# A change to a kernel

A Trainium2 kernel in Tile. Each change is traced through the code before it is run; then its result is given, and at the end why.

## The inputs

From the reference program:

~~~python
D_MODEL = 1024
BATCH = 1
SEQ = 2048
DEPTH = 1
DEC_BATCH = 1
DEC_SEQ = 512
PAST_LEN = 128
GRID_W = 64
Q_BLOCK = 128
ROPE_THETA = 10000.0
EPS = 1e-6
A_HEADS = 8
A_KV_HEADS = 2
A_HEAD_DIM = 64
A_WIDTH = A_HEADS * A_HEAD_DIM
B_HEADS = 8
B_NOPE = 64
B_ROPE = 32
B_V = 64
B_Q_RANK = 384
B_KV_RANK = 256
B_WIDTH = B_HEADS * B_V
IN_SIZES = (A_HEADS * A_HEAD_DIM, A_KV_HEADS * A_HEAD_DIM, A_KV_HEADS * A_HEAD_DIM, A_WIDTH,
            B_Q_RANK, B_KV_RANK, B_ROPE, B_WIDTH, D_MODEL, D_MODEL)
IN_WIDTH = sum(IN_SIZES)
kernel_name = 'hybrid_gqa_mla_encoder'
_drawn_inputs = setup_inputs
def setup_inputs(seed: int = 0) -> dict:
    key = jax.random.key(seed)
    ks = jax.random.split(key, 20)
    f32 = jnp.float32
    def nrm(k, shape, s):
        return jax.random.normal(k, shape, f32) * s
    def gain(k, d):
        return 1.0 + 0.02 * jax.random.normal(k, (DEPTH, d), f32)
    return {
        'x_prompt': jax.random.normal(ks[0], (BATCH, SEQ, D_MODEL), f32),
        'x_sample': jax.random.normal(ks[1], (DEC_BATCH, DEC_SEQ, D_MODEL), f32),
        'c_prompt': jax.random.normal(ks[2], (BATCH, D_MODEL), f32),
        'c_sample': jax.random.normal(ks[3], (DEC_BATCH, D_MODEL), f32),
        'ada_w': nrm(ks[4], (DEPTH, D_MODEL, 3 * D_MODEL), 0.2 * D_MODEL ** -0.5),
        'ada_b': nrm(ks[5], (DEPTH, 3 * D_MODEL), 0.02),
        'pre_norm_g': gain(ks[6], D_MODEL),
        'post_norm_g': gain(ks[7], D_MODEL),
        'w_in': nrm(ks[8], (DEPTH, D_MODEL, IN_WIDTH), D_MODEL ** -0.5),
        'a_q_norm_g': gain(ks[9], A_HEAD_DIM),
        'a_k_norm_g': gain(ks[10], A_HEAD_DIM),
        'b_q_norm_g': gain(ks[11], B_Q_RANK),
        'b_q_up': nrm(ks[12], (DEPTH, B_Q_RANK, B_HEADS * (B_NOPE + B_ROPE)), B_Q_RANK ** -0.5),
        'b_kv_norm_g': gain(ks[13], B_KV_RANK),
        'b_kv_up': nrm(ks[14], (DEPTH, B_KV_RANK, B_HEADS * (B_NOPE + B_V)), B_KV_RANK ** -0.5),
        'a_out': nrm(ks[15], (DEPTH, A_WIDTH, D_MODEL), A_WIDTH ** -0.5),
        'b_out': nrm(ks[16], (DEPTH, B_WIDTH, D_MODEL), B_WIDTH ** -0.5),
        'w_o': nrm(ks[17], (DEPTH, D_MODEL, D_MODEL), D_MODEL ** -0.5),
    }
def setup_inputs(seed=0):
    import zlib
    import numpy as np
    out = dict(_drawn_inputs(seed))
    spreads = {}
    factors = {'pre_norm_g': 8.0,
     'post_norm_g': 8.0,
     'a_q_norm_g': 8.0,
     'a_k_norm_g': 8.0,
     'b_q_norm_g': 8.0,
     'b_kv_norm_g': 8.0}
    for name, (base, spread) in spreads.items():
        noise = np.random.default_rng([zlib.crc32(name.encode()), seed]).standard_normal(out[name].shape)
        drawn = base * np.exp(spread * noise) if base else spread * noise
        out[name] = jnp.asarray(drawn.astype(out[name].dtype))
    for name, factor in factors.items():
        out[name] = (out[name] * factor).astype(out[name].dtype)
    return out
~~~

## The kernel

This version passes the check below. Parts that the changes do not touch are left out, as marked.

~~~python
import numpy as np
import concourse.bass as bass
import concourse.tile as tile
from concourse import mybir
from concourse.masks import make_identity
F32 = mybir.dt.float32
F32R = mybir.dt.float32r
AF = mybir.ActivationFunctionType
ALU = mybir.AluOpType
AX = mybir.AxisListType
PSUM = bass.MemoryType.PSUM
DRAM = bass.MemoryType.DRAM
P = 128
D = 1024
KD = D // P
NP_TOK = 2048
NS_TOK = 512
NTOK = NP_TOK + NS_TOK
CH = 512
NCH = NTOK // CH
EPS = 1e-6
SC_A = 64 ** -0.5
SC_B = 96 ** -0.5
C_AQ, C_AG, C_BQ, C_BKV, C_BG = 0, 768, 1280, 1664, 1952
def emit(tc, x_prompt, x_sample, c_prompt, c_sample, ada_w, ada_b, pre_g, post_g, w_in,
# ... lines 26 to 29 left out
    def nm(s):
        uid[0] += 1
        return f"{s}_{uid[0]}"
    def dma(out, in_):
        nc.sync.dma_start(out=out, in_=in_)
    def x_rows(t0, n):
        if t0 < NP_TOK:
            return x_prompt[0, t0:t0 + n, :]
        return x_sample[0, t0 - NP_TOK:t0 - NP_TOK + n, :]
    def y_rows(t0, n):
        if t0 < NP_TOK:
            return y_prompt[0, t0:t0 + n, :]
        return y_sample[0, t0 - NP_TOK:t0 - NP_TOK + n, :]
    def f32(ap):
        return ap.bitcast(F32)
    def split(src, h, l):
        nc.scalar.copy(out=h, in_=src)
        nc.vector.tensor_tensor(out=l, in0=src, in1=f32(h), op=ALU.subtract)
    def rstd(pool, ss, n, width):
        r = pool.tile([P, width], F32, tag="rs", name=nm("rs"), bufs=4)
        nc.gpsimd.tensor_scalar(out=r, in0=ss, scalar1=1.0 / n, scalar2=EPS, op0=ALU.mult, op1=ALU.add)
        r2 = pool.tile([P, width], F32, tag="rs2", name=nm("rs2"), bufs=4)
        nc.gpsimd.tensor_tensor(out=r2, in0=r, in1=mhalf[:, 0:width], op=ALU.pow)
        return r2
    def rope(pool, ps3, cc, ss, H, d, r, out3):
        hf = d // 2
        t1 = pool.tile([P, H, d], F32, tag="rp1", name=nm("rp1"), bufs=2)
        t2 = pool.tile([P, H, d], F32, tag="rp2", name=nm("rp2"), bufs=2)
        def bc(a, w):
            return a.unsqueeze(1).to_broadcast([P, H, w])
# ... lines 60 to 62 left out
        if r is None:
            nc.vector.tensor_tensor(out=out3, in0=t1, in1=t2, op=ALU.add)
        else:
            nc.vector.tensor_tensor(out=t1, in0=t1, in1=t2, op=ALU.add)
            nc.vector.tensor_tensor(out=out3, in0=t1, in1=r.unsqueeze(2).to_broadcast([P, H, d]), op=ALU.mult)
    dram_cm = tc.tile_pool(name="dram", bufs=1, space=DRAM)
    const_cm = tc.tile_pool(name="const", bufs=1)
    with dram_cm as dram, const_cm as const:
        def dt(name, *shape):
            return dram.tile(list(shape), F32, name=name)
        aq_s = [dt(f"aq{s}", 4, P, NTOK) for s in "hl"]
        ak_s = [dt(f"ak{s}", P, NTOK) for s in "hl"]
        va_s = dt("va", NTOK, 2, P)
        lq_s = [dt(f"lq{s}", 3, P, NTOK) for s in "hl"]
        lk_s = [dt(f"lk{s}", 2, P, NTOK) for s in "hl"]
        kr_s = [dt(f"kr{s}", 32, NTOK) for s in "hl"]
        bqn_s = [dt(f"bqn{s}", 4, P, NTOK) for s in "hl"]
        bqr_s = [dt(f"bqr{s}", 256, NTOK) for s in "hl"]
        bkn_s = [dt(f"bkn{s}", 4, P, NTOK) for s in "hl"]
        vb_s = dt("vb", NTOK, 8, P)
        g_s = [dt("ga", 4, P, NTOK), dt("gb", 4, P, NTOK)]
        m_s = [dt("ma", 8, P, NTOK), dt("mb", 8, P, NTOK)]
        o_s = [dt("oa", 4, P, NTOK), dt("ob", 4, P, NTOK)]
        sums = [dt("sa", NCH, 2, 8, CH), dt("sb", NCH, 2, 8, CH)]
        rsum = [dt("ra", NCH, 8, CH), dt("rb", NCH, 8, CH)]
        gp_s = dt("gps", 16, P)
        ident = const.tile([P, P], F32, name="ident")
        make_identity(nc, ident)
        mhalf = const.tile([P, 8], F32, name="mhalf")
        nc.gpsimd.memset(mhalf, -0.5)
        av = const.tile([P, 8, 2], F32, name="av")
        bv = const.tile([P, 8, 2], F32, name="bv")
        env = locals()
        h4 = in_proj(tc, nc, env)
        wt = attention(tc, nc, env, h4)
        tail(tc, nc, env, wt)
class Pool:
    def __init__(self, tc, name, side="left", space=None):
        kw = {"side": side} if space is None else {"space": space}
        self.cm = tc.tile_pool(name=name, bufs=1, reuse_waits="tile", **kw)
        self.pool = self.cm.__enter__()
    def tile(self, *a, **k):
        return self.pool.tile(*a, **k)
    def close(self):
        self.cm.__exit__(None, None, None)
UP_LAG = 8
UP_FILL = 48
LEAD = 7
BACK = 3
class NS:
    def __init__(self, d):
        self.__dict__.update(d)
def in_proj(tc, nc, env):
    e = NS(env)
    dma, nm, split, rope, f32 = e.dma, e.nm, e.split, e.rope, e.f32
    ip = Pool(tc, "ip", "left")
    hb = Pool(tc, "hb", "left")
    pp = Pool(tc, "ip_ps", space=PSUM)
    ha = Pool(tc, "ha", "right")
    xp = [Pool(tc, "xp", "right")]
    sp = [None]
    ada = Pool(tc, "ada", "right")
    def mm_bank():
        return pp.tile([P, CH], F32, tag="mm", name=nm("mm"), bufs=5)
    def tr_bank():
        return pp.tile([P, CH], F32, tag="tr", name=nm("tr"), bufs=3)
    xt = {}
    xbufs = [7]
    vec = ip.tile([56, P], F32, name="vec")
# ... lines 132 to 136 left out
    vps = tr_bank()
    nc.tensor.transpose(out=vps[:, 0:56], in_=vec, identity=e.ident[0:56, 0:56])
    vecT = ip.tile([P, 56], F32, name="vecT")
    nc.vector.tensor_copy(out=vecT, in_=vps[:, 0:56])
    cs = ip.tile([P, 16], F32, name="cs")
    nc.scalar.activation(out=cs, in_=vecT[:, 0:16], func=AF.Exp, scale=-1.0)
    nc.vector.tensor_scalar(out=cs, in0=cs, scalar1=1.0, scalar2=None, op0=ALU.add)
    nc.vector.reciprocal(out=cs, in_=cs)
    nc.vector.tensor_tensor(out=cs, in0=cs, in1=vecT[:, 0:16], op=ALU.mult)
    csv = cs.rearrange("p (g k) -> p k g", k=8)
    def ada_load(third, pool, tag, bufs, ks):
        out = []
        for k in ks:
            w = pool.tile([P, D], F32, tag=tag, name=nm("wada"), bufs=bufs)
            dma(w, e.ada_w[0, k * P:(k + 1) * P, third * D:(third + 1) * D])
            out.append(w)
        return out
    def ada_third(ws):
        mps = [mm_bank() for _ in range(2)]
        for k, w in enumerate(ws):
            for hf in range(2):
                nc.tensor.matmul(mps[hf][0:2, :], lhsT=csv[:, k, :], rhs=w[:, hf * CH:(hf + 1) * CH],
                                 start=(k == 0), stop=(k == KD - 1))
        row = ip.tile([2, D], F32, tag="mrow", name=nm("mrow"), bufs=1)
        for hf in range(2):
            nc.vector.tensor_copy(out=row[:, hf * CH:(hf + 1) * CH], in_=mps[hf][0:2, :])
        ps = tr_bank()
        for f in range(8):
            nc.tensor.transpose(out=ps[:, 2 * f:2 * f + 2], in_=row[:, f * P:(f + 1) * P], identity=e.ident[0:2, 0:2])
        return ps[:, 0:16].rearrange("p (f g) -> p f g", g=2)
    def bvec(i):
        return vecT[:, i:i + 8].unsqueeze(2).to_broadcast([P, 8, 2])
    def load_w(c0, n):
        out = []
        for kh in range(2):
            raw = ip.tile([P, 4, 384], F32, tag="wraw", name=nm("wraw"), bufs=2)
            dma(raw[:, :, 0:n], e.w_in[0, kh * 512:(kh + 1) * 512, c0:c0 + n].rearrange("(k p) n -> p k n", p=P))
            h = ip.tile([P, 4, 384], F32R, tag="wh", name=nm("wh"), bufs=4)
            l = ip.tile([P, 4, 384], F32R, tag="wl", name=nm("wl"), bufs=4)
            nc.scalar.copy(out=h[:, :, 0:n], in_=raw[:, :, 0:n])
            nc.gpsimd.tensor_tensor(out=l[:, :, 0:n], in0=raw[:, :, 0:n], in1=f32(h[:, :, 0:n]), op=ALU.subtract)
            out.append((h, l))
        return out
    def load_xt(c, tt):
        t = xp[0].tile([P, D], F32, tag="x", name=nm("x"), bufs=xbufs[0])
        dma(t, e.x_rows(c * CH + tt * P, P))
        xt.setdefault(c, []).append(t)
    with tc.manual_schedule(engines={mybir.EngineType.SP}):
        for tt in range(2):
# ... lines 186 to 193 left out
    m1 = ada_third(w1)
    nc.vector.tensor_tensor(out=e.av, in0=m1, in1=bvec(40), op=ALU.add)
    nc.vector.tensor_scalar(out=e.av, in0=e.av, scalar1=1.0, scalar2=None, op0=ALU.add)
    nc.vector.tensor_tensor(out=e.av, in0=e.av, in1=bvec(16), op=ALU.mult)
    m0 = ada_third(w0)
    nc.vector.tensor_tensor(out=e.bv, in0=m0, in1=bvec(32), op=ALU.add)
    hts = {}
    def stat(c):
        for tt in range(len(xt.get(c, ())), 4):
            load_xt(c, tt)
        for t in xt[c]:
            ss = ip.tile([P, 2], F32, tag="ss2", name=nm("ss2"), bufs=4)
            for hf in range(2):
                junk = ip.tile([P, CH], F32, tag="junk", name=nm("junk"), bufs=1)
                nc.scalar.activation(out=junk, in_=t[:, hf * CH:(hf + 1) * CH], func=AF.Square,
                                     accum_out=ss[:, hf:hf + 1])
            nc.gpsimd.tensor_tensor(out=ss[:, 0:1], in0=ss[:, 0:1], in1=ss[:, 1:2], op=ALU.add)
            r = e.rstd(ip, ss[:, 0:1], D, 1)
            nc.vector.tensor_scalar(out=t, in0=t, scalar1=r, scalar2=None, op0=ALU.mult)
    def prep(c, first):
        g = 0 if c < 4 else 1
        tiles = xt.pop(c)
        pool = ha if first else hb
        hh = pool.tile([P, KD, CH], F32R, tag="hh", name=nm("hh"), bufs=1)
        hl = pool.tile([P, KD, CH], F32R, tag="hl", name=nm("hl"), bufs=1)
        for k in range(KD):
            ps = tr_bank()
            for tt in range(4):
                nc.tensor.transpose(out=ps[:, tt * P:(tt + 1) * P], in_=tiles[tt][:, k * P:(k + 1) * P],
                                    identity=e.ident)
            if k % 2:
# ... lines 225 to 231 left out
    gq = ip.tile([P, 64], F32, name="gq")
    gk = ip.tile([P, 64], F32, name="gk")
    dma(gq, e.aq_g[0].partition_broadcast(P))
    dma(gk, e.ak_g[0].partition_broadcast(P))
    gbq = ip.tile([P, 384], F32, name="gbq")
    gbk = ip.tile([P, 256], F32, name="gbk")
    dma(gbq, e.bq_g[0].partition_broadcast(P))
    dma(gbk, e.bkv_g[0].partition_broadcast(P))
    def make_table(c):
        ta = sp[0].tile([P, 4, P], F32, tag="ta", name=nm("ta"), bufs=1)
        dma(ta, e.tab_a[tok0(c):tok0(c) + CH, :].rearrange("(t p) d -> p t d", p=P))
        tb = sp[0].tile([P, 4, 256], F32, tag="tab", name=nm("tb"), bufs=2)
        def gb(g, a, b):
            return g[:, a:b].unsqueeze(1).to_broadcast([P, 4, b - a])
        for i, g in enumerate((gq, gk)):
            o = 128 * i
            nc.vector.tensor_tensor(out=tb[:, :, o:o + 64], in0=ta[:, :, 0:64], in1=gb(g, 0, 64), op=ALU.mult)
            nc.vector.tensor_tensor(out=tb[:, :, o + 64:o + 96], in0=ta[:, :, 64:96], in1=gb(g, 32, 64), op=ALU.mult)
            nc.vector.tensor_tensor(out=tb[:, :, o + 96:o + 128], in0=ta[:, :, 96:128], in1=gb(g, 0, 32), op=ALU.mult)
        tab[c] = tb
    def tm_mm(w, n, c, tt):
        ps = mm_bank()
        hh, hl = hts[c]
        i = 0
        for k in range(KD):
            wh, wl = (a[:, k % 4, 0:n] for a in w[k // 4])
            a = hh[:, k, tt * P:(tt + 1) * P]
            b = hl[:, k, tt * P:(tt + 1) * P]
            for lt, rt in ((a, wh), (a, wl), (b, wh)):
                nc.tensor.matmul(ps[:, 0:n], lhsT=lt, rhs=rt, start=(i == 0), stop=(i == 23))
                i += 1
        return ps
    def heads_stat(ps, H):
        sq = sp[0].tile([P, 384], F32, tag="sq", name=nm("sq"), bufs=2)
        nc.scalar.activation(out=sq[:, 0:H * 64], in_=ps[:, 0:H * 64], func=AF.Square)
        ss = sp[0].tile([P, 8], F32, tag="ss8", name=nm("ss8"), bufs=2)
        nc.vector.tensor_reduce(out=ss[:, 0:H], in_=sq[:, 0:H * 64].rearrange("p (h d) -> p h d", d=64),
                                axis=AX.X, op=ALU.add)
        return e.rstd(sp[0], ss[:, 0:H], 64, H)
    def rot_tile():
        return sp[0].tile([P, 384], F32, tag="rot", name=nm("rot"), bufs=5)
    def to_fm(tiles, c0, m, dst):
        ps = tr_bank()
        for tt in range(4):
            nc.tensor.transpose(out=ps[0:m, tt * P:(tt + 1) * P], in_=tiles[tt][:, c0:c0 + m], identity=e.ident)
        h = sp[0].tile([P, CH], F32R, tag="oh", name=nm("oh"), bufs=2)
        l = sp[0].tile([P, CH], F32R, tag="ol", name=nm("ol"), bufs=2)
        split(ps[0:m, :], h[0:m, :], l[0:m, :])
        dma(dst[0], f32(h[0:m, :]))
        dma(dst[1], f32(l[0:m, :]))
    tab = {}
    def tok0(c):
        return (c % 4) * CH
    def heads3(ap, d):
        return ap.rearrange("p (h d) -> p h d", d=d)
    def proc_a1(w, c):
        tb = tab[c]
        tiles = []
        for tt in range(4):
            ps = tm_mm(w, 384, c, tt)
            r = heads_stat(ps, 6)
            o = rot_tile()
            rope(sp[0], heads3(ps[:, 0:384], 64), tb[:, tt, 0:64], tb[:, tt, 64:128], 6, 64, r, heads3(o, 64))
            tiles.append(o)
        for hp in range(3):
            to_fm(tiles, hp * P, P, [s[hp, :, c * CH:(c + 1) * CH] for s in e.aq_s])
    def proc_a2(w, c):
        tb = tab.pop(c)
        tiles = []
        for tt in range(4):
# ... lines 302 to 308 left out
            v = sp[0].tile([P, 2, 2, 64], F32R, tag="va", name=nm("va"), bufs=2)
# ... lines 310 to 315 left out
    def lat_norm(ps, n, gain, out):
        sq = sp[0].tile([P, 384], F32, tag="sq", name=nm("sq"), bufs=2)
        ss = sp[0].tile([P, 1], F32, tag="ss1", name=nm("ss1"), bufs=4)
        nc.scalar.activation(out=sq[:, 0:n], in_=ps[:, 0:n], func=AF.Square, accum_out=ss)
        r = e.rstd(sp[0], ss, n, 1)
        nc.vector.scalar_tensor_tensor(out=out, in0=ps[:, 0:n], scalar=r, in1=gain, op0=ALU.mult, op1=ALU.mult)
    def proc_b1(w, c):
        tiles = []
        for tt in range(4):
            ps = tm_mm(w, 384, c, tt)
            o = rot_tile()
            lat_norm(ps, 384, gbq, o)
            tiles.append(o)
        for k in range(3):
            to_fm(tiles, k * P, P, [s[k, :, c * CH:(c + 1) * CH] for s in e.lq_s])
    def proc_b2(w, c):
        tb = sp[0].tile([P, 4, 64], F32, tag="tbb", name=nm("tbb"), bufs=2)
# ... lines 333 to 344 left out
    def gate_group(c0, n):
        def proc(w, c):
            for f in range(n // P):
                ps = mm_bank()
                for _ in gate_mm(nc, ps, hts[c], lambda k: [a[:, k % 4, f * P:(f + 1) * P] for a in w[k // 4]]):
                    pass
                g = ip.tile([P, CH], F32, tag="gt", name=nm("gt"), bufs=2)
                nc.scalar.activation(out=g, in_=ps, func=AF.Sigmoid)
                dst, silu = gate_dst(e, c0 + f * P)
                if silu:
                    nc.vector.tensor_tensor(out=g, in0=ps, in1=g, op=ALU.mult)
                dma(dst[:, c * CH:(c + 1) * CH], g)
                yield
        return proc
    def gate_vec():
        m2 = ada_third(ada_load(2, xp[0], "x", 7, range(KD)))
        gpf = ip.tile([P, 2, 8], F32, name="gpf")
        nc.vector.tensor_tensor(out=gpf.rearrange("p g f -> p f g"), in0=m2, in1=bvec(48), op=ALU.add)
        nc.vector.tensor_tensor(out=gpf, in0=gpf, in1=vecT[:, 24:32].unsqueeze(1).to_broadcast([P, 2, 8]),
                                op=ALU.mult)
        gps = tr_bank()
        nc.tensor.transpose(out=gps[0:16, 0:P], in_=gpf.rearrange("p g f -> p (g f)"), identity=e.ident)
        gpr = ip.tile([16, P], F32, name="gpr")
        nc.vector.tensor_copy(out=gpr, in_=gps[0:16, 0:P])
        dma(e.gp_s, gpr)
# ... lines 370 to 439 left out
    def rest(middle):
        with tc.manual_schedule(engines={mybir.EngineType.SP, mybir.EngineType.PE}):
            ups = up_proj(tc, nc, e, up, mm_bank, sets[-1], upws)
            next(ups)
            for _ in range(UP_FILL):
                next(filler)
            done = UP_FILL
            for n, _ in enumerate(ups):
                if n == 4:
                    middle()
                for _ in range(8):
                    next(filler)
                    done += 1
            while done % (3 * KD):
                next(filler)
                done += 1
        up.close()
        upw.close()
        pp.close()
        return done
    return ha, fl, filler, cur, rest
def gate_dst(e, col):
    if col < C_BG:
        return e.g_s[0][(col - C_AG) // P], True
    if col < C_BG + 512:
        return e.g_s[1][(col - C_BG) // P], True
    j = (col - C_BG - 512) // P
    return e.m_s[j // 8][j % 8], False
def gate_mm(nc, ps, ht, w):
    hh, hl = ht
    i = 0
    for k in range(KD):
        wh, wl = w(k)
        for lt, rt in ((wh, hh), (wh, hl), (wl, hh)):
            nc.tensor.matmul(ps, lhsT=lt, rhs=rt[:, k, :], start=(i == 0), stop=(i == 23))
            i += 1
            yield True
def late_gates(nc, e, fl, bank, ht):
    c = NCH - 1
    cols = [C_AG + i * P for i in range(4)] + [C_BG + i * P for i in range(20)]
    def load(col):
        h = fl.tile([P, KD, P], F32R, tag="h", name=e.nm("fh"), bufs=2)
        l = fl.tile([P, KD, P], F32R, tag="l", name=e.nm("fl"), bufs=2)
        for kh in range(2):
            ks = slice(4 * kh, 4 * kh + 4)
            raw = fl.tile([P, 4, P], F32, tag="raw", name=e.nm("raw"), bufs=2)
            e.dma(raw, e.w_in[0, kh * 512:(kh + 1) * 512, col:col + P].rearrange("(k p) n -> p k n", p=P))
            nc.scalar.copy(out=h[:, ks, :], in_=raw)
            nc.gpsimd.tensor_tensor(out=l[:, ks, :], in0=raw, in1=e.f32(h[:, ks, :]), op=ALU.subtract)
        return h, l
    ahead = [load(cols[0]), load(cols[1])]
    yield True
    for i, col in enumerate(cols):
        h, l = ahead.pop(0)
        ps = bank()
        for n, _ in enumerate(gate_mm(nc, ps, ht, lambda k: (h[:, k, :], l[:, k, :]))):
            if n == 23:
                g = fl.tile([P, CH], F32, tag="g", name=e.nm("fg"), bufs=1)
                nc.scalar.copy(out=g, in_=ps)
                e.dma(gate_dst(e, col)[0][:, c * CH:(c + 1) * CH], g)
                if i + 2 < len(cols):
                    ahead.append(load(cols[i + 2]))
            yield True
def up_weights(nc, e, pool, raws):
    out = []
    for name, nk, n in (("wqn", 3, CH), ("wqr", 3, 256), ("wkn", 2, CH), ("wkv", 2, CH)):
        out.append([pool.tile([P, nk, n], F32R, name=e.nm(f"{name}{s}")) for s in "hl"])
    wq_n, wq_r, wk_n, wk_v = out
    n = 0
    for src, nk, width, parts in ((e.b_kv_up, 2, 128, ((wk_n, 0, 64), (wk_v, 64, 128))),
                                  (e.b_q_up, 3, 96, ((wq_n, 0, 64), (wq_r, 64, 96)))):
        for k in range(nk):
            rp, tag = raws[n % len(raws)]
            n += 1
            raw = rp.tile([P, 8 * width], F32, tag=tag, name=e.nm("uraw"), bufs=1)
# ... lines 515 to 520 left out
def up_proj(tc, nc, e, up, bank, chunks, weights):
    dma, nm, split, rope, f32 = e.dma, e.nm, e.split, e.rope, e.f32
    wq_n, wq_r, wk_n, wk_v = weights
    def mm3(ps, nk, st, mv):
        i = 0
        for k in range(nk):
            for a, b in ((0, 0), (0, 1), (1, 0)):
                nc.tensor.matmul(ps, lhsT=st(a, k), rhs=mv(b, k), start=(i == 0), stop=(i == 3 * nk - 1))
                i += 1
    def out_fm(ps, dst):
        h = up.tile([P, CH], F32R, tag="uh", name=nm("uh"), bufs=2)
        l = up.tile([P, CH], F32R, tag="ul", name=nm("ul"), bufs=2)
        split(ps, h, l)
        dma(dst[0], f32(h))
        dma(dst[1], f32(l))
    def latents(src, nk, sl):
        t = [up.tile([P, nk, CH], F32R, tag=f"lat{s}", name=nm("lat"), bufs=1) for s in "hl"]
        for s in range(2):
            dma(f32(t[s]), src[s][:, :, sl].rearrange("k p t -> p k t"))
        return t
    for c in chunks:
# ... lines 542 to 545 left out
        for hp in range(4):
            fs = slice(hp * P, (hp + 1) * P)
            ps = bank()
            mm3(ps, 2, lambda a, k: wk_n[a][:, k, fs], lambda b, k: lk[b][:, k, :])
            out_fm(ps, [s[hp, :, sl] for s in e.bkn_s])
            yield True
        for tt in range(4):
            ts = slice(tt * P, (tt + 1) * P)
            ps = bank()
            mm3(ps, 2, lambda a, k: lk[a][:, k, ts], lambda b, k: wk_v[b][:, k, :])
            v = up.tile([P, 8, 2, 64], F32R, tag="uv", name=nm("uv"), bufs=1)
            split(ps.rearrange("p (h d) -> p h d", d=64), v[:, :, 0, :], v[:, :, 1, :])
# ... lines 558 to 562 left out
        for hp in range(4):
            fs = slice(hp * P, (hp + 1) * P)
            ps = bank()
            mm3(ps, 3, lambda a, k: wq_n[a][:, k, fs], lambda b, k: lq[b][:, k, :])
            out_fm(ps, [s[hp, :, sl] for s in e.bqn_s])
            yield True
        tb = up.tile([P, 4, 64], F32, tag="utb", name=nm("utb"), bufs=1)
# ... lines 570 to 572 left out
        for tt in range(4):
            ts = slice(tt * P, (tt + 1) * P)
            ps = bank()
            mm3(ps[:, 0:256], 3, lambda a, k: lq[a][:, k, ts], lambda b, k: wq_r[b][:, k, :])
            rt = up.tile([P, 256], F32, tag="urt", name=nm("urt"), bufs=4)
            rope(up, ps[:, 0:256].rearrange("p (h d) -> p h d", d=32), tb[:, tt, 0:32], tb[:, tt, 32:64],
                 8, 32, None, rt.rearrange("p (h d) -> p h d", d=32))
            rts.append(rt)
            yield True
        for q in range(2):
            ps = bank()
            for tt in range(4):
                nc.tensor.transpose(out=ps[:, tt * P:(tt + 1) * P], in_=rts[tt][:, q * P:(q + 1) * P],
                                    identity=e.ident)
            out_fm(ps, [s[q * P:(q + 1) * P, sl] for s in e.bqr_s])
# ... lines 588 to 590 left out
def attention(tc, nc, env, h4):
    e = NS(env)
    dma, nm, f32 = e.dma, e.nm, e.f32
    ha, fl, filler, cur, rest = h4
    kp = Pool(tc, "kp", "left")
    kv = [[], []]
    for i in range(2):
        kv[0].append([kp.tile([P, NP_TOK], F32R, name=f"k{s}{i}") for s in (1, 2)]
                     + [kp.tile([P, NP_TOK // P, 192], F32R, name=f"vt{i}")])
    def pads(k1, k2, vt):
        nc.vector.memset(f32(k2[64:128, :]), 0.0)
        nc.vector.memset(f32(k2[64:65, :]), 1.0)
        nc.vector.memset(f32(vt[:, :, 0:64]), 1.0)
    for t in kv[0]:
        pads(*t)
    k3s = []
    for n in (NP_TOK, NS_TOK):
        k3 = kp.tile([P, n], F32R, name=f"k3{n}")
        nc.gpsimd.memset(f32(k3), 0.0)
        nc.gpsimd.memset(f32(k3[64:65, :]), 1.0)
        k3s.append(k3)
    qzs = []
    def zero_q(pool):
        qz = pool.tile([P, CH], F32R, name=nm("qz"))
        nc.vector.memset(f32(qz), 0.0)
        qzs.append(qz)
    zero_q(kp)
    zero_q(kp)
    onesr = kp.tile([P, 64], F32R, name="onesr")
    nc.vector.memset(f32(onesr), 1.0)
    kcur = {"n": [0, 0]}
    def load_k(br, kvh, smp):
        key = (br, kvh, smp)
        if key in kcur:
            return kcur[key]
        t0, n = (NP_TOK, NS_TOK) if smp else (0, NP_TOK)
        sl = slice(t0, t0 + n)
        k1, k2, vt = kv[smp][kcur["n"][smp] % len(kv[smp])]
        kcur["n"][smp] += 1
        rows = slice(64 * (kvh % 2), 64 * (kvh % 2) + 64)
        if br == 0:
            for s in range(2):
                dma(f32(k1[64 * s:64 * s + 64, :]), e.ak_s[s][rows, sl])
            dma(f32(k2[0:64, :]), e.ak_s[0][rows, sl])
            vsrc = e.va_s[sl, kvh, :]
        else:
            for s in range(2):
                dma(f32(k1[64 * s:64 * s + 64, :]), e.bkn_s[s][kvh // 2, rows, sl])
            dma(f32(k2[0:64, :]), e.bkn_s[0][kvh // 2, rows, sl])
            for s in range(2):
                dma(f32(k2[64 + 32 * s:96 + 32 * s, :]), e.kr_s[s][:, sl])
            vsrc = e.vb_s[sl, kvh, :]
        dma(f32(vt[:, :, 64:192]), vsrc.rearrange("(t p) d -> p t d", p=P))
        if br == 1 and ("k3", smp) not in kcur:
            dma(f32(k3s[smp][0:32, :]), e.kr_s[0][:, sl])
            kcur["k3", smp] = True
        kcur[key] = (k1, k2, vt)
        return kcur[key]
    def keys(br, h, c):
        return load_k(br, h // 4 if br == 0 else h, int(c == 4))
    def q_src(br, h, c):
        sl = slice(c * CH, (c + 1) * CH)
        rows = slice(64 * (h % 2), 64 * (h % 2) + 64)
        return [s[h // 2, rows, sl] for s in (e.aq_s if br == 0 else e.bqn_s)], \
            [s[32 * h:32 * h + 32, sl] for s in e.bqr_s]
    def start(i, br, h, c):
        j = Job()
        j.br, j.h, j.c = br, h, c
        smp = int(c == 4)
        j.nk = (NS_TOK if smp else NP_TOK) // P
        j.nc = j.nk // 4
        j.k1, j.k2, j.vt = keys(br, h, c)
        j.k3 = k3s[smp]
        qn, qr = q_src(br, h, c)
        j.qz = qzs[i % 3]
        j.qm = kp.tile([P, CH], F32R, tag="qm", name=nm("qm"), bufs=4)
        if br == 0:
            dma(f32(j.qm), qn[0].partition_broadcast(2))
            j.km = j.k1
            j.scale = SC_A
        else:
            dma(f32(j.qm[0:64, :]), qn[0])
            dma(f32(j.qm[64:128, :]), qr[0].partition_broadcast(2))
            j.km = j.k2
            j.scale = SC_B
        j.mx = kp.tile([P, 4, 4], F32, tag="mx", name=nm("mx"), bufs=3)
        return j
    started = {}
    def first():
        started[0] = start(0, 0, 0, 0)
    filled = rest(first)
    with tc.tile_pool(name="at", bufs=1, side="left", reuse_waits="tile") as at, \
            tc.tile_pool(name="at_ps", bufs=1, space=PSUM, reuse_waits="tile") as pp:
        def pv_bank():
            return pp.tile([P, CH], F32, tag="pv", name=nm("pv"), bufs=3)
        def mp_bank():
            return pp.tile([P, CH], F32, tag="mp", name=nm("mp"), bufs=2)
        cur[0] = pv_bank
        zero_q(at)
        kv[1].append([at.tile([P, NS_TOK], F32R, name=f"sk{s}") for s in (1, 2)]
                     + [at.tile([P, NS_TOK // P, 192], F32R, name="svt")])
        pads(*kv[1][0])
        def start_main(i, br, h, c):
            qn, qr = q_src(br, h, c)
            qz = qzs[i % 3]
            if br == 0:
                dma(f32(qz[0:64, :]), qn[1])
                return lambda j, ks: ((j.k1[:, ks], j.qm), (j.k2[:, ks], qz))
            q1 = at.tile([P, CH], F32R, tag="q1", name=nm("q1"), bufs=2)
            q2 = at.tile([P, CH], F32R, tag="q2", name=nm("q2"), bufs=2)
            dma(f32(q1), qn[0].partition_broadcast(2))
            dma(f32(q2[0:64, :]), qn[1])
            dma(f32(q2[64:128, :]), qr[0].partition_broadcast(2))
            dma(f32(qz[0:32, :]), qr[1])
            return lambda j, ks: ((j.k1[:, ks], q1), (j.k2[:, ks], q2), (j.k3[:, ks], qz))
        def max_stream(specs, jobs):
            for i, sp in enumerate(specs):
                j = started.pop(i, None) or start(i, *sp)
                jobs.append(j)
                for qt in range(4):
                    for kc in range(j.nc):
                        ps = mp_bank()
                        nc.tensor.matmul(ps, lhsT=j.qm[:, qt * P:(qt + 1) * P], rhs=j.km[:, kc * CH:(kc + 1) * CH],
                                         start=True, stop=True)
                        nc.vector.tensor_reduce(out=j.mx[:, qt, kc:kc + 1], in_=ps, axis=AX.X, op=ALU.max)
                        if (qt, kc) != (3, j.nc - 1):
                            yield True
                if j.nc > 1:
                    m = at.tile([P, 4], F32, tag="m1", name=nm("m1"), bufs=2)
                    nc.vector.tensor_reduce(out=m, in_=j.mx, axis=AX.X, op=ALU.max)
                else:
                    m = j.mx[:, :, 0]
                def row(j=j, m=m):
                    ps = mp_bank()
                    nc.tensor.transpose(out=ps[0:4, 0:P], in_=m, identity=e.ident)
                    mr = at.tile([4, P], F32R, tag="mr", name=nm("mr"), bufs=2)
                    nc.scalar.mul(out=mr, in_=ps[0:4, 0:P], mul=-1.0)
                    dma(f32(j.qz[64:65, :]), f32(mr))
                later(2, row)
                yield True
        def scores(j, kt):
            ks = slice(kt * P, (kt + 1) * P)
            if kt == 0:
                j.acc = at.tile([P, 2, CH], F32, tag="acc", name=nm("acc"), bufs=2)
                j.hs, j.ls = [], []
            st = pp.tile([P, CH], F32, tag="st", name=nm("st"), bufs=3)
            ps = j.passes(j, ks)
            for i, (a, b) in enumerate(ps):
                nc.tensor.matmul(st, lhsT=a, rhs=b, start=(i == 0), stop=(i == len(ps) - 1))
            if kt % 2 == 0:
                j.hs.append(at.tile([P, 2, CH], F32R, tag="ph", name=nm("ph"), bufs=5))
            h = j.hs[-1][:, kt % 2, :]
            nc.scalar.activation(out=h, in_=st, func=AF.Exp, scale=j.scale)
            nc.scalar.activation(out=st, in_=st, func=AF.Exp, scale=j.scale)
            l = at.tile([P, CH], F32R, tag="pl", name=nm("pl"), bufs=5)
            nc.vector.tensor_tensor(out=l, in0=st, in1=f32(h), op=ALU.subtract)
            j.ls.append(l)
            if kt % 2 == 1 and kt > 1:
                nc.gpsimd.tensor_tensor(out=j.acc, in0=f32(j.hs[0]) if kt == 3 else j.acc, in1=f32(j.hs[-1]),
                                        op=ALU.add)
        def values(j, kt):
            if kt == 0:
                j.X = pv_bank()
                j.Y = pv_bank()
            a, b = kt == 0, kt == j.nk - 1
            nc.tensor.matmul(j.X, lhsT=j.vt[:, kt, 64:192], rhs=j.hs[kt // 2][:, kt % 2, :], start=a, stop=b)
            nc.tensor.matmul(j.Y, lhsT=j.vt[:, kt, 0:128], rhs=j.ls[kt], start=a, stop=b)
            if b:
                finish(j)
        def finish(j):
            acc = j.acc
            eng = nc.vector if (j.br, j.h) == (1, 7) and j.c > 2 else nc.gpsimd
            xs = at.tile([P, CH], F32, tag="xs", name=nm("xs"), bufs=1)
            ys = at.tile([P, CH], F32, tag="ys", name=nm("ys"), bufs=2)
            nc.scalar.copy(out=xs, in_=j.X)
            nc.scalar.copy(out=ys, in_=j.Y)
            s = at.tile([64, CH], F32, tag="s", name=nm("s"), bufs=1)
            def add1():
                nc.vector.tensor_tensor(out=s, in0=xs[64:128, :], in1=ys[64:128, :], op=ALU.add)
            def add2():
                nc.vector.tensor_tensor(out=s, in0=xs[0:64, :], in1=s, op=ALU.add)
                dma(e.o_s[j.br][j.h // 2, 64 * (j.h % 2):64 * (j.h % 2) + 64, j.c * CH:(j.c + 1) * CH], s)
            later(1, add1)
            later(2, add2)
            eng.tensor_tensor(out=acc[:, 0, :], in0=acc[:, 0, :], in1=acc[:, 1, :], op=ALU.add)
            ah = at.tile([P, CH], F32R, tag="ah", name=nm("ah"), bufs=1)
            al = at.tile([P, CH], F32R, tag="al", name=nm("al"), bufs=1)
            nc.scalar.copy(out=ah, in_=acc[:, 0, :])
            eng.tensor_tensor(out=al, in0=acc[:, 0, :], in1=f32(ah), op=ALU.subtract)
            def sums():
                Z = mp_bank()
                nc.tensor.matmul(Z[0:64, :], lhsT=onesr, rhs=ah, start=True, stop=False)
                nc.tensor.matmul(Z[0:64, :], lhsT=onesr, rhs=al, start=False, stop=True)
                nc.scalar.copy(out=ys[32:33, :], in_=Z[32:33, :])
                sm = e.sums[j.br][j.c]
                dma(sm[0, j.h:j.h + 1, :], ys[32:33, :])
                dma(sm[1, j.h:j.h + 1, :], ys[0:1, :])
                if j.h == 7:
                    rr = at.tile([P, 2, 32], F32, tag="rr", name=nm("rr"), bufs=2)
                    dma(rr, sm.rearrange("s h (i q) -> (h i) s q", q=32))
                    nc.gpsimd.tensor_tensor(out=rr[:, 0, :], in0=rr[:, 0, :], in1=rr[:, 1, :], op=ALU.add)
                    nc.vector.reciprocal(out=rr[:, 0, :], in_=rr[:, 0, :])
                    dma(e.rsum[j.br][j.c].rearrange("h (i q) -> (h i) q", q=32), rr[:, 0, :])
            later(8, sums)
        specs = [(br, h, c) for br in range(2) for h in range(8) for c in range(5)]
        nks = [NS_TOK // P if sp[2] == 4 else NP_TOK // P for sp in specs] + [0]
        jobs = []
        clock = [0]
        queue = []
        def later(steps, f):
            queue.append((clock[0] + steps, len(jobs), f))
            queue.sort(key=lambda q: q[0])
        def due(last=False):
            while queue and (last or queue[0][0] <= clock[0]):
                queue.pop(0)[2]()
        stream = max_stream(specs, jobs)
        done = [0]
        def advance(to):
            while done[0] < to and next(stream, None) is not None:
                done[0] += 1
        steps = [(i, kt) for i, n in enumerate(nks[:-1]) for kt in range(n)]
        wt = None
        n_a = sum(1 for i, _ in steps if specs[i][0] == 0)
        left = 24 * KD * 3 - filled - 2 * (nks[0] + LEAD)
        used = 0
        with tc.manual_schedule(engines={mybir.EngineType.PE}):
# ... lines 817 to 821 left out
            passes = {0: start_main(0, *specs[0])}
            for g in range(len(steps) + BACK):
                clock[0] = g
                if g < len(steps):
                    i, kt = steps[g]
                    if kt == 0:
                        for k in range(i + 1, min(i + 4, len(specs))):
                            keys(*specs[k])
                        if i + 1 < len(specs):
                            passes[i + 1] = start_main(i + 1, *specs[i + 1])
                        jobs[i].passes = passes.pop(i)
                        if specs[i][0] == 1 and wt is None:
                            for _ in filler:
                                pass
# ... lines 836 to 839 left out
                            for k in range(4):
                                later(16 * k, lambda k=k: wa.append(
                                    load_split(nc, e, wt, wt, "wa", e.a_out, k, nc.gpsimd)))
                    scores(jobs[i], kt)
                advance(nks[0] + LEAD + g + 1)
                due()
                while used < left and used * n_a < left * (g + 1):
                    next(filler, None)
                    used += 1
                if g >= BACK:
                    i, kt = steps[g - BACK]
                    values(jobs[i], kt)
            due(True)
    kp.close()
    return wt, wa
def load_split(nc, e, wt, pool, name, src, k, eng):
    raw = wt.tile([P, D], F32, tag="raw", name=e.nm("raw"), bufs=2)
    e.dma(raw, src[0, k * P:(k + 1) * P, :])
    h, l = (pool.tile([P, D], F32R, name=f"{name}{s}{k}") for s in "hl")
    nc.scalar.copy(out=h, in_=raw)
    eng.tensor_tensor(out=l, in0=raw, in1=e.f32(h), op=ALU.subtract)
    return h, l
def tail(tc, nc, env, wt_):
    e = NS(env)
    dma, nm, split, f32 = e.dma, e.nm, e.split, e.f32
    T = 256
    wt, wa = wt_
    def load(t0):
        sl = slice(t0, t0 + T)
        out = []
        for br in range(2):
            o = wt.tile([P, 4, T], F32, tag="o", name=nm("o"), bufs=2)
            gt = wt.tile([P, 4, T], F32, tag="g", name=nm("g"), bufs=1)
            rt = wt.tile([P, 4, T], F32, tag="rt", name=nm("rt"), bufs=1)
            dma(o, e.o_s[br][:, :, sl].rearrange("k p t -> p k t"))
            dma(gt, e.g_s[br][:, :, sl].rearrange("k p t -> p k t"))
            c, u0 = t0 // CH, t0 % CH
            rsv = e.rsum[br][c].rearrange("(k two) t -> two k t", two=2)
            for i in range(2):
                dma(rt[64 * i:64 * i + 64], rsv[i, :, u0:u0 + T].partition_broadcast(64))
            nc.gpsimd.tensor_tensor(out=o, in0=o, in1=rt, op=ALU.mult)
            if t0 >= NP_TOK:
                sg = wt.tile([P, 4, T], F32, tag="rt", name=nm("sg"), bufs=1)
                nc.scalar.activation(out=sg, in_=gt, func=AF.Sigmoid)
                nc.vector.tensor_tensor(out=gt, in0=gt, in1=sg, op=ALU.mult)
            nc.gpsimd.tensor_tensor(out=o, in0=o, in1=gt, op=ALU.mult)
            out.append(o)
        return out
    nxt = load(0)
    with tc.tile_pool(name="tl", bufs=1, side="left", reuse_waits="tile") as tl, \
            tc.tile_pool(name="tl_ps", bufs=1, space=PSUM, reuse_waits="tile") as pp:
        wb, wo = [], []
        gp = None
        for t0 in range(0, NTOK, T):
            sl = slice(t0, t0 + T)
            if t0 in (0, NP_TOK):
                gp = tl.tile([P, D], F32, tag="gp", name=nm("gp"), bufs=1)
                g = 0 if t0 == 0 else 1
                dma(gp, e.gp_s[8 * g:8 * g + 8, :].rearrange("f p -> (f p)").partition_broadcast(P))
            y = []
            for br in range(2):
                h = tl.tile([P, 4, T], F32R, tag=f"yh{br}", name=nm("yh"), bufs=1)
                l = tl.tile([P, 4, T], F32R, tag=f"yl{br}", name=nm("yl"), bufs=1)
                for k in range(4):
                    split(nxt[br][:, k, :], h[:, k, :], l[:, k, :])
                y.append((h, l))
            if t0 == 0:
                for src, w, name, n in ((e.b_out, wb, "wb", 4), (e.w_o, wo, "wo", KD)):
                    for k in range(n):
                        w.append(load_split(nc, e, wt, tl, name, src, k, nc.vector if k % 2 else nc.gpsimd))
            if t0 + T < NTOK:
                nxt = load(t0 + T)
            mh = tl.tile([P, KD, T], F32R, tag="mh", name=nm("mh"), bufs=1)
            ml = tl.tile([P, KD, T], F32R, tag="ml", name=nm("ml"), bufs=1)
            m0 = tl.tile([P, KD, T], F32, tag="m0", name=nm("m0"), bufs=1)
            for br, dp in [(br, dp) for br in range(2) for dp in range(KD // 2)]:
                ds = slice(2 * dp, 2 * dp + 2)
                mt = tl.tile([P, 2, T], F32, tag="mt", name=nm("mt"), bufs=3)
# ... lines 918 to 920 left out
                ps = pp.tile([P, 2, T], F32, tag="ab", name=nm("ab"), bufs=4)
# ... lines 922 to 936 left out
            for tt in range(T // P):
                xt = wt.tile([P, D], F32, tag="raw", name=nm("x"), bufs=2)
                dma(xt, e.x_rows(t0 + tt * P, P))
                ts = slice(tt * P, (tt + 1) * P)
                ss = tl.tile([P, 2], F32, tag="ss", name=nm("ss"), bufs=2)
                zs = []
                for hf in range(2):
                    fs = slice(hf * CH, (hf + 1) * CH)
                    z = pp.tile([P, CH], F32, tag="z", name=nm("z"), bufs=4)
# ... lines 946 to 950 left out
                    junk = tl.tile([P, CH], F32, tag="t", name=nm("junk"), bufs=2)
                    nc.scalar.activation(out=junk, in_=z, func=AF.Square, accum_out=ss[:, hf:hf + 1])
                    zs.append(z)
                sm = tl.tile([P, 1], F32, tag="sm", name=nm("sm"), bufs=2)
                nc.gpsimd.tensor_tensor(out=sm, in0=ss[:, 0:1], in1=ss[:, 1:2], op=ALU.add)
                r = e.rstd(tl, sm, D, 1)
                for hf in range(2):
                    fs = slice(hf * CH, (hf + 1) * CH)
                    t = tl.tile([P, CH], F32, tag="t", name=nm("t"), bufs=2)
# ... lines 960 to 963 left out
_INS = ['x_prompt', 'x_sample', 'c_prompt', 'c_sample', 'ada_w', 'ada_b', 'pre_norm_g', 'post_norm_g', 'w_in',
        'a_q_norm_g', 'a_k_norm_g', 'b_q_norm_g', 'b_q_up', 'b_kv_norm_g', 'b_kv_up', 'a_out', 'b_out', 'w_o']
_OUTS = [((1, NP_TOK, D), 'float32'), ((1, NS_TOK, D), 'float32')]
def rope_table(n, d):
    pos = np.arange(n)
    row = (pos // 64).astype(np.float32)
    col = (pos % 64).astype(np.float32)
    da = d // 2
    inv = np.float32(10000.0) ** (-np.arange(0, da, 2, dtype=np.float32) / np.float32(da))
    inv = inv.astype(np.float32)
    ang = np.concatenate([row[:, None] * inv, col[:, None] * inv], axis=-1)
    c, s = np.cos(ang), np.sin(ang)
    return np.ascontiguousarray(np.concatenate([c, c, -s, s], axis=-1).astype(np.float32))
def kernel(**inputs):
# ... lines 978 to 981 left out
    for name in _INS:
        a = np.ascontiguousarray(inputs[name])
        arrays[f"in_{name}"] = a
        args.append(nc.dram_tensor(f"in_{name}", a.shape, mybir.dt.from_np(a.dtype), kind="ExternalInput").ap())
    for name, d in (("tab_a", 64), ("tab_b", 32)):
        a = rope_table(NP_TOK, d)
        arrays[name] = a
        args.append(nc.dram_tensor(name, a.shape, mybir.dt.from_np(a.dtype), kind="ExternalInput").ap())
    for i, (shape, dtype) in enumerate(_OUTS):
        args.append(nc.dram_tensor(f"out_{i}", shape, mybir.dt.from_np(np.dtype(dtype)), kind="ExternalOutput").ap())
# ... lines 992 to 996 left out
~~~

## The check

Each version is built for the chip and then run in the instruction-level simulator with its race detector on. The run must end, and the outputs must be finite and agree with the reference within bounds. A version can fail by a data race, a semaphore race, a deadlock, NaN or inf, wrong values, a read of memory that it has not written, or a refusal by the build. The simulator fills memory that was never written with NaN and refuses most reads of bytes that still belong to an earlier tile. Tile gives a tile its slot at its first write; tiles of one tag take their slots in the order in which the code first writes them, while other ready work may be reordered; a deadlock over slots is found when the kernel is built.

## Change 1, to the kernel above

~~~diff
--- before.py
+++ after.py
@@ -770,8 +770,8 @@
             def add2():
                 nc.vector.tensor_tensor(out=s, in0=xs[0:64, :], in1=s, op=ALU.add)
                 dma(e.o_s[j.br][j.h // 2, 64 * (j.h % 2):64 * (j.h % 2) + 64, j.c * CH:(j.c + 1) * CH], s)
-            later(1, add1)
-            later(2, add2)
+            add1()
+            add2()
             eng.tensor_tensor(out=acc[:, 0, :], in0=acc[:, 0, :], in1=acc[:, 1, :], op=ALU.add)
             ah = at.tile([P, CH], F32R, tag="ah", name=nm("ah"), bufs=1)
             al = at.tile([P, CH], F32R, tag="al", name=nm("al"), bufs=1)
@@ -791,7 +791,7 @@
                     nc.gpsimd.tensor_tensor(out=rr[:, 0, :], in0=rr[:, 0, :], in1=rr[:, 1, :], op=ALU.add)
                     nc.vector.reciprocal(out=rr[:, 0, :], in_=rr[:, 0, :])
                     dma(e.rsum[j.br][j.c].rearrange("h (i q) -> (h i) q", q=32), rr[:, 0, :])
-            later(8, sums)
+            later(6, sums)
         specs = [(br, h, c) for br in range(2) for h in range(8) for c in range(5)]
         nks = [NS_TOK // P if sp[2] == 4 else NP_TOK // P for sp in specs] + [0]
         jobs = []
@@ -799,7 +799,6 @@
         queue = []
         def later(steps, f):
             queue.append((clock[0] + steps, len(jobs), f))
-            queue.sort(key=lambda q: q[0])
         def due(last=False):
             while queue and (last or queue[0][0] <= clock[0]):
                 queue.pop(0)[2]()
~~~

### Trace

1. Hunks in order.
 - `finish`: `add1()` and `add2()` run at once instead of 1 and 2 steps later. Touched: `xs` (1 slot), `ys` (2), `s` (1), the DMA to `o_s`.
 - `finish`: `later(8, sums)` becomes `later(6, sums)`. Touched: `ah`, `al` (1 slot each), `ys`, an `mp` bank, `rr`.
 - `later`: the sort by due step goes. The queue is now in order of insertion; `due` is unchanged.

2. Early adds. `xs` and `ys` are fully written by the two `nc.scalar.copy` lines above the calls. `s` is written by `add1`, read and rewritten by `add2`, then read by the DMA, all in code order, and Tile supplies the semaphores. `ys[32:33]` is overwritten only later, in `sums`. Both SBUF inputs of `add1` start at partition 64. This closes.

3. Does `sums` at +6 alone upset a FIFO queue? Let S_i be the first step of job i. `finish(i)` runs at g = S_{i+1}+2, so `sums` is due at S_{i+1}+8. `advance` reaches 24+g, so the row of a 16-step job k is queued at S_k-8 and due at S_k-6. After job i, with job i+1 of 16 steps, the row of a 16-step job i+2 is queued at S_{i+1}+8, in `advance`, just before `due` pops that `sums`. For a 4-step job k, the row is queued at S_k-20 and due at S_k-18, before the neighbouring `sums` enters. In this regular traffic insertion order equals due order.

4. What else calls `later`? The line `for k in range(4): later(16 * k, ...)` runs once, at the first job of branch 1: i = 40, g = S_40 = 8*(4*16+4) = 544. Due steps are 544, 560, 576, 592. `sums` of job 38 (finish at 542, due 548) stands in front. At 548 it and the first `wa` entry pop. The head is then due at 560, with 576 and 592 behind it.

5. `due` tests only `queue[0][0]`. `sums` of job 39 enters at 546, behind all four `wa` entries, due 552; it runs only at 592. The row of job 41 enters at 552 and is needed by `scores(41, 0)` at 560; it too comes at 592. So job 41 would be scored with the row that job 38 left in `qzs[2]`, and job 43, which begins at 592, would change shift after its first key tile. By values alone that is a fault, but slots come first.

6. What does the late `sums` of job 39 hold? `ah` and `al` have `bufs=1`, and both are read by its Z matmuls. `finish(40)` at 562 writes `ah` for job 40 from `acc[:, 0, :]`; that write needs job 39's slot, which stays taken until the matmuls issued at 592. So `acc` of job 40 stays unread and is not released.

7. `acc` has `bufs=2`. Job 41 takes job 39's slot, which is free because job 39's `ah` and `al` were written after `sums` of job 38 at 548. Job 42 starts at 576; its first `acc` write, at kt = 3 (g = 579), needs job 40's slot. That add on GpSimd cannot run before 592's matmuls.

8. Does the PE reach 592 without it? The `ph` tag has `bufs=5`, one tile per two key tiles. Job 42's tiles for kt 0-1 up to 8-9 fill five slots, and `j.hs[0]` and `j.hs[-1]` are read by the stalled add. At kt = 10 (g = 586) a sixth tile is needed; no slot is free, since tiles 0 and 1 await the first add and the later ones await adds into the same `acc`. `values(42, 10)` at g = 589 reads that tile on the PE.

9. The PE is under `tc.manual_schedule(engines={mybir.EngineType.PE})`, so its matmuls keep the code's order: `values` of 589 precede the Z matmuls of 592. The cycle: PE values(42,10) waits for the exp into `ph`; that waits for the `acc` add of job 42; that waits for `acc` of job 40; that waits for `ah` of job 40; that waits for job 39's Z matmuls, later on the PE. Reordering on ACT, DVE or GpSimd does not break it.

10. Could `pv` or `m1` matter earlier? `Y` of job 41 is held because `ys` (2 slots) still has job 39's, but three `pv` banks leave two for job 42, and the filler is already drained. `m1` of job 43 only waits on the DVE, and other DVE work can pass it. Neither opens the cycle.

11. Weighing: the slot cycle is certain and is found while building, ahead of the stale rows of step 5, which would give wrong or overflowing values. The omitted lines 836 to 839 do not alter the printed `later` calls. The forecast is a deadlock.

Verdict before the run: it deadlocks (chance of passing: 3 in 100).

### Result

The version deadlocked.

~~~text
DeadlockException: Deadlock detected!
Tile raw_6921_28089 (needed by I-28090, InstDMACopy from kernel.py::34) is waiting for a slot of tag 'raw' of pool 'wt' (bufs=2); all of that tag's slots are held by raw_6919_28077, raw_6920_28083.
Tile ah_4476_19154 (needed by I-19156, InstTensorCopy from kernel.py::778) is waiting for a slot of tag 'ah' of pool 'at' (bufs=1); all of that tag's slots are held by ah_4403_18873.
Tile q1_4600_19615 (needed by I-19617, InstDMACopy from kernel.py::34) is waiting for a slot of tag 'q1' of pool 'at' (bufs=2); all of that tag's slots are held by q1_4458_19091, q1_4528_19354.
Tile q2_4601_19616 (needed by I-19618, InstDMACopy from kernel.py::34) is waiting for a slot of tag 'q2' of pool 'at' (bufs=2); all of that tag's slots are held by q2_4459_19092, q2_4529_19355.
Tile g_6932_28150 (needed by I-28153, InstDMACopy from kernel.py::34) is waiting for a slot of tag 'g' of pool 'wt' (bufs=1); all of that tag's slots are held by g_6912_28041.
Tile ys_4544_19409 (needed by I-19411, InstTensorCopy from kernel.py::766) is waiting for a slot of tag 'ys' of pool 'at' (bufs=2); all of that tag's slots are held by ys_4401_18865, ys_4474_19146.
Tile acc_4530_19360 (needed by I-19429, InstTensorTensor from kernel.py::749) is waiting for a slot of tag 'acc' of pool 'at' (bufs=2); all of that tag's slots are held by acc_4388_18822, acc_4460_19097.
Tile m1_4571_19505 (needed by I-19506, InstTensorReduce from kernel.py::720) is waiting for a slot of tag 'm1' of pool 'at' (bufs=2); all of that tag's slots are held by m1_4431_18978, m1_4501_19242.
Tile ph_4578_19531 (needed by I-19532, InstActivation from kernel.py::743) is waiting for a slot of tag 'ph' of pool 'at' (bufs=5); all of that tag's slots are held by ph_4532_19365, ph_4540_19398, ph_4554_19441, ph_4561_19469, ph_4568_19497.
[cut]
~~~

## Trying a fix

Steps 5 to 9 found it. `ah_4476` (job 40) waits for `ah_4403` (job 39); `acc_4530` (job 42) waits behind `acc_4388` (40) and `acc_4460` (41); `ph_4578` lacks a sixth slot. The message is cut. Due entries must run past a later-due head.

~~~diff
--- before.py
+++ after.py
@@ -801,6 +801,7 @@
             queue.append((clock[0] + steps, len(jobs), f))
         def due(last=False):
-            while queue and (last or queue[0][0] <= clock[0]):
-                queue.pop(0)[2]()
+            for q in [q for q in queue if last or q[0] <= clock[0]]:
+                queue.remove(q)
+                q[2]()
         stream = max_stream(specs, jobs)
         done = [0]
~~~

`due` now runs every entry whose step has come, so `sums` of job 39 runs at 552 and the row of job 41 at 554, despite `wa` entries due at 560 to 592. The early adds, the delay of 6 and the unsorted queue stay. No printed callback calls `later` while the list is walked, and the final flush keeps `sums` of jobs 78 and 79 in order. The remaining risk is a hidden fault in the earlier adds or sums. Chance of passing: 91 in 100.

The patched version passed the check.

The pass confirms that running each entry at its due step removes the deadlock; the patched version was not run on a chip. It cures the fault and adds no waits by hand: the early adds, the delay of 6 and the unsorted queue all stay. It gives up only the strict order of insertion. The early adds and the shorter delay were not tested alone. No other printed queue needs mending.

## Why change 1 failed

The rule is the code's: a queue tested only at its head must keep its earliest due entry there, or else the drain must look at every entry. `due` looks only at `queue[0][0]`. The original kernel had the same `due` and the same spaced `later(16 * k, ...)`; the removed `queue.sort(key=lambda q: q[0])` protected them.

On a chip. The build stops while the instructions are being ordered, so no program exists and nothing reaches a chip.

The trace in hindsight. The forecast was right. Steps 4 to 9 decided it and hold but for one word of step 6: the spaced `later(16 * k, ...)` entries block the head from 548, and `ah`, `acc` and `ph` then run out. Step 6 says that `acc` of job 40 "stays unread", but the in-place add in `finish` needs no `ah` slot and does read it; the copy into `ah` and the subtraction into `al` are what wait, so the slot is held all the same. Step 11 rested on left-out lines when it said they "do not alter the printed `later` calls"; the result fits that. The stale rows of step 5 are a second fault of the same lost sort, which the deadlock hid. That step names jobs 41 and 43; job 42 belongs there too, since its row, due at 570, would come only at 592, after its last scores at 591. The patched version runs those rows when due, and so does not have this fault.

To carry over. When a change drops the sort of a deferred-work queue whose drain tests only the head, list every caller's delay: one batch with long delays holds back all later entries, and the single-slot tiles that they read can then close a cycle.
